# Moving the RMS-norm square sums off the matmul engine, and reordering the work around the first MLP block of each layer and the pool mapping

A Trainium2 kernel in raw Bass, reviewed for correctness before it was run.

## The reference

~~~python
import math
import jax, jax.numpy as jnp
from jax import lax
import numpy as np
D_MODEL = 1024
BATCH = 1
SEQ = 512
DEPTH = 2
N_MIXERS = 2
QK_DIM = 64
V_DIM = 2 * QK_DIM
N_HEADS = D_MODEL // V_DIM
ROPE_DIM = QK_DIM // 4
ROPE_THETA = 500000.0
Q_BLOCK = 128
POOL_WINDOWS = (2, 4, 8, 16)
N_POOL_GROUPS = len(POOL_WINDOWS)
POOL_GROUP = D_MODEL // N_POOL_GROUPS
D_FF = 4 * D_MODEL
EPS = 1e-6
LAMBDA_STD = 0.1
kernel_name = "hybrid_diffattn_multiscale_pool_encoder"
def rmsnorm(x, g):
    xf = x.astype(jnp.float32)
    y = xf * lax.rsqrt(jnp.mean(xf * xf, axis=-1, keepdims=True) + EPS) * g.astype(jnp.float32)
    return y.astype(x.dtype)
def lambda_init_fn(layer_idx):
    return 0.8 - 0.6 * math.exp(-0.3 * layer_idx)
def rope_tables(positions):
    inv_freq = ROPE_THETA ** (-jnp.arange(0, ROPE_DIM, 2, dtype=jnp.float32) / ROPE_DIM)
    ang = positions.astype(jnp.float32)[..., None] * inv_freq
    return jnp.cos(ang)[:, None], jnp.sin(ang)[:, None]
def partial_rope(x, cos, sin):
    half = ROPE_DIM // 2
    xf = x.astype(jnp.float32)
    x1, x2, xp = xf[..., :half], xf[..., half:ROPE_DIM], xf[..., ROPE_DIM:]
    rot = jnp.concatenate([x1 * cos - x2 * sin, x2 * cos + x1 * sin, xp], axis=-1)
    return rot.astype(x.dtype)
def diff_attention(h, cos, sin, w_qkv, w_o, q_gain, k_gain, lam_q1, lam_k1, lam_q2, lam_k2,
                   sub_gain, lambda_init):
    B, S, D = h.shape
    qkv = h @ w_qkv
    q, k, v = qkv[..., :D], qkv[..., D:2 * D], qkv[..., 2 * D:]
    q = q.reshape(B, S, N_HEADS, 2, QK_DIM).transpose(3, 0, 2, 1, 4)
    k = k.reshape(B, S, N_HEADS, 2, QK_DIM).transpose(3, 0, 2, 1, 4)
    v = v.reshape(B, S, N_HEADS, V_DIM).transpose(0, 2, 1, 3)
    q = partial_rope(rmsnorm(q, q_gain), cos, sin)
    k = partial_rope(rmsnorm(k, k_gain), cos, sin)
    scale = 1.0 / math.sqrt(QK_DIM)
    lam = (jnp.exp(jnp.sum(lam_q1.astype(jnp.float32) * lam_k1.astype(jnp.float32)))
           - jnp.exp(jnp.sum(lam_q2.astype(jnp.float32) * lam_k2.astype(jnp.float32)))
           + lambda_init)
    n_blk = S // Q_BLOCK
    qb = q.reshape(2, B, N_HEADS, n_blk, Q_BLOCK, QK_DIM).transpose(3, 0, 1, 2, 4, 5)
    def attend_block(q_blk):
        s = jnp.einsum('mbhqd,mbhkd->mbhqk', q_blk, k).astype(jnp.float32) * scale
        p = jax.nn.softmax(s, axis=-1)
        a = p[0] - lam * p[1]
        return jnp.einsum('bhqk,bhkv->bhqv', a.astype(v.dtype), v)
    o = lax.map(attend_block, qb)
    o = o.transpose(1, 2, 0, 3, 4).reshape(B, N_HEADS, S, V_DIM)
    o = rmsnorm(o, sub_gain) * (1.0 - lambda_init)
    o = o.transpose(0, 2, 1, 3).reshape(B, S, N_HEADS * V_DIM)
    return o @ w_o
def multiscale_pool(h, w_group, ch_scale):
    B, S, D = h.shape
    hf = h.astype(jnp.float32)
    cs = jnp.concatenate([jnp.zeros((B, 1, D), jnp.float32), jnp.cumsum(hf, axis=1)], axis=1)
    t = jnp.arange(S)
    pooled = []
    for g, w in enumerate(POOL_WINDOWS):
        lo = jnp.clip(t - w // 2, 0, S)
        hi = jnp.clip(t + w // 2, 0, S)
        csg = cs[..., g * POOL_GROUP:(g + 1) * POOL_GROUP]
        tot = jnp.take(csg, hi, axis=1) - jnp.take(csg, lo, axis=1)
        cnt = (hi - lo).astype(jnp.float32)[None, :, None]
        pooled.append(tot / cnt)
    mean = jnp.concatenate(pooled, axis=-1)
    diff = (mean - hf).astype(h.dtype).reshape(B, S, N_POOL_GROUPS, POOL_GROUP)
    y = jnp.einsum('bsgc,gcd->bsgd', diff, w_group).reshape(B, S, D)
    return y * ch_scale
def sqrelu_mlp(h, w1, w2):
    return jnp.square(jax.nn.relu(h @ w1)) @ w2
def setup_inputs(seed: int = 0) -> dict:
    key = jax.random.key(seed)
    ks = jax.random.split(key, 20)
    n_attn = (DEPTH + N_MIXERS - 1) // N_MIXERS
    n_pool = DEPTH // N_MIXERS
    f32 = jnp.float32
    nrm = lambda k, shape, s: jax.random.normal(k, shape, f32) * s
    x = jax.random.normal(ks[0], (BATCH, SEQ, D_MODEL), f32)
    offsets = jax.random.randint(ks[1], (BATCH, 1), 0, 4096, dtype=jnp.int32)
    positions = (offsets + jnp.arange(SEQ, dtype=jnp.int32)[None, :]).astype(jnp.int32)
    return {
        "x": x,
        "positions": positions,
        "norm_mix": 1.0 + nrm(ks[2], (DEPTH, D_MODEL), 0.05),
        "norm_mlp": 1.0 + nrm(ks[3], (DEPTH, D_MODEL), 0.05),
        "attn_w_qkv": nrm(ks[4], (n_attn, D_MODEL, 3 * D_MODEL), D_MODEL ** -0.5),
        "attn_w_o": nrm(ks[5], (n_attn, N_HEADS * V_DIM, D_MODEL), (N_HEADS * V_DIM) ** -0.5),
        "attn_q_gain": 1.0 + nrm(ks[6], (n_attn, QK_DIM), 0.05),
        "attn_k_gain": 1.0 + nrm(ks[7], (n_attn, QK_DIM), 0.05),
        "attn_lam_q1": nrm(ks[8], (n_attn, QK_DIM), LAMBDA_STD),
        "attn_lam_k1": nrm(ks[9], (n_attn, QK_DIM), LAMBDA_STD),
        "attn_lam_q2": nrm(ks[10], (n_attn, QK_DIM), LAMBDA_STD),
        "attn_lam_k2": nrm(ks[11], (n_attn, QK_DIM), LAMBDA_STD),
        "attn_sub_gain": 1.0 + nrm(ks[12], (n_attn, V_DIM), 0.05),
        "pool_w": nrm(ks[13], (n_pool, N_POOL_GROUPS, POOL_GROUP, POOL_GROUP), POOL_GROUP ** -0.5),
        "pool_scale": 0.5 + nrm(ks[14], (n_pool, D_MODEL), 0.05),
        "mlp_w1": nrm(ks[15], (DEPTH, D_MODEL, D_FF), D_MODEL ** -0.5),
        "mlp_w2": nrm(ks[16], (DEPTH, D_FF, D_MODEL), D_FF ** -0.5),
    }
def reference(x, positions, norm_mix, norm_mlp, attn_w_qkv, attn_w_o, attn_q_gain, attn_k_gain,
              attn_lam_q1, attn_lam_k1, attn_lam_q2, attn_lam_k2, attn_sub_gain,
              pool_w, pool_scale, mlp_w1, mlp_w2):
    cos, sin = rope_tables(positions)
    for i in range(DEPTH):
        j = i // N_MIXERS
        h = rmsnorm(x, norm_mix[i])
        if i % N_MIXERS == 0:
            y = diff_attention(h, cos, sin, attn_w_qkv[j], attn_w_o[j], attn_q_gain[j], attn_k_gain[j],
                               attn_lam_q1[j], attn_lam_k1[j], attn_lam_q2[j], attn_lam_k2[j],
                               attn_sub_gain[j], lambda_init_fn(i))
        else:
            y = multiscale_pool(h, pool_w[j], pool_scale[j])
        x = x + y.astype(x.dtype)
        h = rmsnorm(x, norm_mlp[i])
        x = x + sqrelu_mlp(h, mlp_w1[i], mlp_w2[i]).astype(x.dtype)
    return x
_drawn_inputs = setup_inputs
def setup_inputs(seed=0):
    import zlib
    import numpy as np
    out = dict(_drawn_inputs(seed))
    spreads = {}
    factors = {'attn_lam_k1': 8.0, 'attn_lam_q2': 8.0}
    for name, (base, spread) in spreads.items():
        noise = np.random.default_rng([zlib.crc32(name.encode()), seed]).standard_normal(out[name].shape)
        drawn = base * np.exp(spread * noise) if base else spread * noise
        out[name] = __import__('jax').numpy.asarray(drawn.astype(out[name].dtype))
    for name, factor in factors.items():
        out[name] = (out[name] * factor).astype(out[name].dtype)
    return out
~~~

## The kernel before

This version passed the check below.

Parts that the change does not touch are left out, as marked.

~~~python
import math
from contextlib import ExitStack
import numpy as np
import concourse.bass as bass
from concourse import mybir
F32 = mybir.dt.float32
F32R = mybir.dt.float32r
I32 = mybir.dt.int32
ALU = mybir.AluOpType
ACT = mybir.ActivationFunctionType
AX = mybir.AxisListType
P = 128
D = 1024
S = 512
DFF = 4096
QK = 64
VD = 128
NH = D // VD
ROPE = QK // 4
HALF = ROPE // 2
THETA = 500000.0
WINDOWS = (2, 4, 8, 16)
NG = len(WINDOWS)
GW = D // NG
EPS = 1e-6
NC = D // P
NT = S // P
BANK = 512
SLAB = 8 * BANK
PIECE = SLAB // 4
FB = 512
NB = DFF // FB
CH = FB // P
LAMBDA_INIT = 0.8 - 0.6 * math.exp(-0.3 * 0)
PAD = max(WINDOWS) // 2
BW = P + 2 * PAD
STEPS = NH * NT
PROJ = ((0, 0), (1, 0), (2, 0), (0, 1), (1, 1), (2, 1))
AHEAD = 3
SUMMED = 6
F_V, F_Y, F_END = 8, 12, 28
def y_filler(f):
    four, k = divmod(f - F_Y, 4)
    return ("w_o", "x")[k // 2], 2 * four + k % 2
def filler_steps():
    at = {(u // 2, u % 2): u * 11 // 16 for u in range(2 * F_V)}
    at |= {(F_V + u // 2, u % 2): 11 + u * 7 // 8 for u in range(2 * (F_Y - F_V))}
    w_o = ((18, 22), (20, 22), (24, 24), (25, 26), (27, 28), (28, 29), (31, 31), (32, 32))
    turned_x = (23, 23, 26, 27, 30, 30, 33, 33)
# ... lines 50 to 53 left out
FILL = filler_steps()
TAKE = {f: FILL[f, 1] + 1 for f in range(F_END)}
TAKE |= {f: max(TAKE[f], TAKE[F_V - 1] + 2) for f in range(F_V, F_Y)}
SPLIT = {4: (0, 1, 2, 3), 5: (5, 6, 7, 8), 6: (15, 16, 18, 19), 7: (27, 28, 29, 30), 8: (34, 34, 35, 35)}
LAST = STEPS + 6
MAP_BANKS = 2
# ... lines 60 to 70 left out
SIDE = side_turns()
SIDE_NO = {(what, n): k for k, (_, what, n) in enumerate(SIDE)}
EXTRA = {step: (what, n) for step, what, n in SIDE if step >= 0}
WO0 = 6
MLP0 = WO0 + 2
POOLS = MLP0 + NB
MLP1 = POOLS + 1
HALF_T = S // 2
A11, A12, A22, S1, S2, S3, S4 = "A11", "A12", "A22", "S1", "S2", "S3", "S4"
B11, B12, B21, B22, T1, T2, T3, T4 = "B11", "B12", "B21", "B22", "T1", "T2", "T3", "T4"
PRODUCTS = ((A11, B11), (S3, T3), (S2, T2), (S1, T1), (A12, B21), (S4, B22), (A22, T4))
NP = len(PRODUCTS)
P1, P7, P6, P5, P2, P3, P4 = range(NP)
PRODUCT_BANK = (4, 6, 0, 2, 4, 6, 2)
BANK_FREED = {P2: P1, P3: P7, P4: P5}
W2_ORDER = (B11, T1, T3, T2, B21, B22, T4)
W2_LO_ORDER = (B11, T3, T1, T2, B21, B22, T4)
PLAIN_ORDER = (B11, B12, B22, B21)
HI_HOME = {B11: 0, B21: 0, T3: 1, B22: 1, T2: 2, T4: 2, T1: 3}
PLAIN_HOME = {B11: 0, B12: 1, B21: 2, B22: 3}
PIECES = (B11, B12, B21, B22)
PIECE_FREED = {B11: P1, B12: P7, B21: P2, B22: P3}
T_ORDER = (T1, T3, T2, T4)
U_ORDER = (A11, S3, S2, S1, A12, S4, A22)
S_ORDER = (S3, S1, S2, S4)
UNITS = ((0, 0), (1, 0), (2, 0), (3, 0), (2, 1), (3, 1), (0, 1), (1, 1))
NU = len(UNITS)
SUM_HOME = {(0, 0): P2, (1, 0): P4, (1, 1): P1, (0, 1): P3}
def plain(b):
    return b % NB == NB - 1
def first(b):
    return b % NB == 0
def w1_slab(b):
# ... lines 104 to 117 left out
def build_trunk(nc, x, positions, norm_mix, norm_mlp, w_qkv, w_o, q_gain, k_gain, lam_q1, lam_k1,
                lam_q2, lam_k2, sub_gain, pool_w, pool_scale, w1, w2, out):
    ctx = ExitStack()
    with ctx:
# ... lines 122 to 143 left out
        def sem(name):
            return ctx.enter_context(nc.semaphore(name))
# ... lines 146 to 240 left out
        pair = [ctx.enter_context(nc.psum_tensor(f"pair{k}", [P, 2, BANK], F32)) for k in range(2)]
        bank = [pair[k // 2][:, k % 2, :] for k in range(4)]
        bank += [ctx.enter_context(nc.psum_tensor(f"bank{k}", [P, BANK], F32)) for k in range(4, 8)]
# ... lines 244 to 307 left out
        xt_turned = sem("xt_turned")
        xt_added = sem("xt_added")
        xo_turned = sem("xo_turned")
        xo_added = sem("xo_added")
        n_hi = sem("n_hi")
        n_lo = sem("n_lo")
        n_squared = sem("n_squared")
        n_summed = sem("n_summed")
        n_stat = sem("n_stat")
        n_v = sem("n_v")
        n_r = sem("n_r")
        n_diag = sem("n_diag")
        n_spread = sem("n_spread")
        n_rbc = sem("n_rbc")
        h1_ready = sem("h1_ready")
        z_done = sem("z_done")
        u_lo_done = sem("u_lo_done")
        zn_ready = sem("zn_ready")
        zn_hi_done = sem("zn_hi_done")
        zn_lo_done = sem("zn_lo_done")
# ... lines 328 to 384 left out
        def _(sp):
# ... lines 386 to 399 left out
            for t in range(NT):
                sp.dma_start(x_again[:, t, :], xv[:, t, :]).then_inc(x_again_loaded[t], 16)
            def load_w1(b, ks):
                for k in ks:
                    load(w1_slab(b), k, w1_piece(b, k))
            def load_pool(ks):
                for k in ks:
                    load(POOLS, k, piece(POOLS, k), 2 * GW)
            def load_w2(b):
                for n in PIECES:
                    if b == 0:
                        sp.wait_ge(wo_ready, 2 * NC)
                    elif first(b):
                        sp.wait_ge(y_ready, y_at(b))
                    else:
                        sp.wait_ge(y_ready, y_at(b - 1) + 2 * PIECE_FREED[n] + 2)
                    sp.dma_start(w2_raw[n][:], w2_piece(b, n)).then_inc(w2_loaded[n], 16)
            load_w1(0, range(4))
            load_w1(1, range(4))
# ... lines 419 to 442 left out
        def _(pool):
            g = nc.gpsimd
            links = [0]
            def link(ins):
                links[0] += 1
                ins.then_inc(pool_chain, 1)
                pool.wait_ge(pool_chain, links[0])
            g.memset(minus_half[:], -0.5).then_inc(consts, 1)
            g.memset(ones[:], 1.0).then_inc(consts, 1)
            link(g.memset(ident[:], 0.0))
            g.affine_select(out=ident[:], in_=ident[:], compare_op=ALU.not_equal, fill=1.0, base=0,
                            pattern=[[-1, P]], channel_multiplier=1).then_inc(consts, 1)
            pool.wait_ge(consts, 1)
            for i in range(HALF):
                freq = g.memset(inv_freq[:, i:i + 1], float(np.float32(THETA ** (-2.0 * i / ROPE))))
            link(freq)
            T = [ropet[:, n, :] for n in range(16)]
            ang, whole, rem, low, turns_, part, cnt = T[4], T[5], T[6], T[7], T[8], T[9], T[10]
            MAGIC = 1.5 * 2.0 ** 23
            TWO_PI = 2.0 * math.pi
            LIMIT = 3.1415925
# ... lines 464 to 473 left out
            def angle_digits():
                pool.wait_ge(pos_loaded, 16)
                link(g.tensor_copy(posf[:], posi[:]))
                link(g.tensor_tensor(ang.rearrange("p (t i) -> p t i", i=HALF),
# ... lines 478 to 506 left out
            def rope_tables():
                pool.wait_ge(rope_act, 1)
                pool.wait_ge(rope_loaded, 16 * 2)
                for n in range(2):
                    for table, src in ((rope_s[n], T[2]), (rope_c[n], T[3])):
# ... lines 512 to 520 left out
            angle_reduced()
            pool.wait_ge(v_done, 1)
            g.tensor_tensor(in_r[:], in_v[:], minus_half[:, 0:NT], ALU.pow).then_inc(r_done, 1)
            rope_tables()
            def qk_square(n):
                pool.wait_ge(qk_copied, n + 1)
                if n >= 2:
                    pool.wait_ge(qk_v_done, n - 1)
                g.tensor_tensor(qsq[n % 2][:], qs[n % 4][:], qs[n % 4][:], ALU.mult).then_inc(qk_squared, 1)
            def qk_root(n):
                pool.wait_ge(qk_v_done, n + 1)
                if n >= 2:
                    pool.wait_ge(qk_ready, n - 1)
                root = g.tensor_tensor(qk_r[:, n % 2, :], qk_v[:, n % 2, :], minus_half[:], ALU.pow)
                if n >= 2 * NT:
# ... lines 536 to 546 left out
            for i in range(LAST + 1):
                if i >= 7 and (i - 7) % NT == 0:
                    h = (i - 7) // NT
                    pool.wait_ge(o_kept, 2 * h + 2)
                    if h:
                        pool.wait_ge(o_v_done, h)
                    g.tensor_tensor(osq[:], oc[:, h % 2, :], oc[:, h % 2, :], ALU.mult).then_inc(o_squared, 1)
                if i >= 8 and (i - 8) % NT == 0:
                    h = (i - 8) // NT
                    pool.wait_ge(o_v_done, h + 1)
                    link(g.tensor_tensor(o_r[:], o_v[:], minus_half[:, 0:NT], ALU.pow))
                    o_tile = oc[:, h % 2, :].rearrange("p (t d) -> p t d", t=NT)
                    g.tensor_tensor(o_tile, o_tile, o_r[:].unsqueeze(2).to_broadcast([P, NT, VD]), ALU.mult)\
                        .then_inc(o_normed, 1)
                for f in range(F_V):
                    if TAKE[f] + 1 == i:
                        qk_root(2 * NT + f)
                for f in range(F_V):
                    if TAKE[f] == i:
                        qk_square(2 * NT + f)
            def norm_sums(m):
                for c in range(SUMMED):
                    pool.wait_ge(n_squared, NC * m + c + 1)
                    if c == 0:
                        if m:
                            pool.wait_ge(n_stat, NT * m)
                        continue
                    first_sum = nsq[:, 0, :] if c == 1 else nsum[:]
                    if c >= 2:
                        pool.wait_ge(n_summed, (SUMMED - 1) * m + c - 1)
                    g.tensor_tensor(nsum[:], first_sum, nsq[:, c % 4, :], ALU.add).then_inc(n_summed, 1)
            def norm_root(m):
                pool.wait_ge(n_v, m + 1)
                g.tensor_tensor(st_r[:, 0:NT], st_v[:, 0:NT], minus_half[:, 0:NT], ALU.pow).then_inc(n_r, 1)
            def w2_sum(b, n):
                if n == T1:
                    pool.wait_ge(w2_loaded[B11], 16 * (b + 1))
                    pool.wait_ge(w2_loaded[B12], 16 * (b + 1))
                    if not first(b):
                        pool.wait_ge(y_ready, y_at(b - 1) + 2 * P3 + 2)
                    one, two = B12, B11
                elif n == T3:
                    pool.wait_ge(w2_loaded[B22], 16 * (b + 1))
                    pool.wait_ge(t_done, t_at(b) + 1)
                    one, two = B22, B12
                elif n == T2:
                    one, two = B22, T1
                else:
                    pool.wait_ge(w2_loaded[B21], 16 * (b + 1))
                    pool.wait_ge(t_done, t_at(b) + 3)
                    if not first(b):
                        pool.wait_ge(y_ready, y_at(b - 1) + 2 * P4 + 2)
                    one, two = T2, B21
                g.tensor_tensor(w2_raw[n][:], w2_raw[one][:], w2_raw[two][:], ALU.subtract).then_inc(t_done, 1)
# ... lines 601 to 620 left out
                    b0, b1, cols = reach(t)
                    part_f, part_hi = band_f[:, band_tile(t), cols], band_hi[:, gi, band_tile(t), cols]
                    link(g.tensor_tensor(part_f, part_f, inv_cnt[:, b0:b1], ALU.mult))
                    link(g.tensor_copy(part_hi, part_f))
                    if t in (0, NT - 1):
                        link(g.tensor_tensor(band_lo[:, gi, t // (NT - 1), cols], part_f, f32(part_hi), ALU.subtract))
                g.memset(st_v[:, 7:8], 0.0).then_inc(band_ready, 1)
            norm_sums(0)
            w2_sum(0, T1)
            norm_root(0)
            w2_sum(0, T3)
            w2_sum(0, T2)
            w2_sum(0, T4)
            for b in range(1, NB - 1):
                for n in T_ORDER:
                    w2_sum(b, n)
                if b <= NG:
                    band(b - 1)
            norm_sums(1)
            norm_root(1)
            w2_sum(NB, T1)
            w2_sum(NB, T3)
            norm_sums(2)
            w2_sum(NB, T2)
            w2_sum(NB, T4)
            norm_root(2)
            for b in range(NB + 1, 2 * NB - 1):
                for n in T_ORDER:
                    w2_sum(b, n)
        @block.scalar
        def _(act):
            a = nc.scalar
            with nc.allow_non_contiguous_dma("input gain as columns and positions, a few KB"):
                act.dma_start(in_col[:], norm_mix[0].rearrange("(c p) -> p c", p=P)).then_inc(in_col_loaded, 16)
                act.dma_start(posi[:], positions.rearrange("a (t p) -> p (a t)", p=P)).then_inc(pos_loaded, 16)
            def split_hi(s, k, slot):
# ... lines 657 to 665 left out
                last.then_inc(w_hi_done, 1)
            def w1_hi(b, k):
                act.wait_ge(raw_loaded[k], w1_slab(b) * 16 + 16)
                if k < 2:
                    act.wait_ge(up_piece, 2 * (b - 1) + k + 1)
                else:
                    act.wait_ge(h1_ready, CH * b)
                a.activation(w_hi[0][:, k * PIECE:(k + 1) * PIECE], raw[k][:], ACT.Copy).then_inc(w_hi_done, 1)
            def pool_w_hi(k):
                act.wait_ge(raw_loaded[k], POOLS * 16 + 16)
                act.wait_ge(y_ready, y_at(NB - 1))
                a.activation(pw_hi[:, k, :], raw[k][:, 0:2 * GW], ACT.Copy).then_inc(w_hi_done, 1)
            def w2_hi(b, n):
                if n in PIECES:
                    act.wait_ge(w2_loaded[n], 16 * (b + 1))
# ... lines 681 to 801 left out
            def norm_ready(m, c):
                done, count = ((wo_added, NC), (xt_added, 0), (pool_added, 0))[m]
                act.wait_ge(done, count + c + 1)
            def norm_hi(m, c):
                norm_ready(m, c)
                a.activation(hT_hi[:, c, :], xT[:, c, :], ACT.Copy, scale=gcol[:, m, c:c + 1]).then_inc(n_hi, 1)
            def norm_square(m, c):
                norm_ready(m, c)
                if c >= 4:
                    act.wait_ge(n_summed, (SUMMED - 1) * m + max(1, c - 4))
                elif m:
                    act.wait_ge(n_stat, NT * m)
                a.activation(nsq[:, c % 4, :], xT[:, c, :], ACT.Square).then_inc(n_squared, 1)
            for c in range(NC):
                norm_tile(0, c)
            def spread_copy(m):
                act.wait_ge(n_spread, m + 1)
                a.activation(r_bc[:], bank[(6 + 4 * m) % 8][:], ACT.Copy).then_inc(n_rbc, 1)
            def square(b, f):
                act.wait_ge(z_done, b * CH + f + 1)
                a.activation(u_raw[:, f, :], u_raw[:, f, :], ACT.Square).then_inc(u_done, 1)
            def part_hi(b, n):
                if n in S_ORDER:
                    act.wait_ge(s_done, s_at(b) + S_ORDER.index(n) + 1)
                else:
                    act.wait_ge(u_done, CH * b + (2 if n == A11 else CH))
                a.activation(u_part_hi[n], u_part[n], ACT.Copy).then_inc(u_hi_done, 1)
            def norm_diag(layer):
                act.wait_ge(n_r, 2 * layer + 1)
                for t in range(NT):
                    a.activation(diag[:, t * P:(t + 1) * P], ident[:], ACT.Copy, scale=st_r[:, t:t + 1]).then_inc(n_diag, 1)
            def up_phase(b):
                if first(b):
                    if b:
                        w2_hi(b, T3)
                        w2_hi(b, T2)
                        w1_hi(b + 1, 0)
                    norm_diag(b // NB)
                    if b == 0:
                        w1_hi(b + 1, 0)
                        w2_hi(b, T3)
                    w1_hi(b + 1, 1)
                    spread_copy(b // NB)
                else:
                    w2_hi(b, T3)
                    w1_hi(b + 1, 0)
                    w2_hi(b, T2)
                    w1_hi(b + 1, 1)
                square(b, 0)
                square(b, 1)
                part_hi(b, A11)
                part_hi(b, S3)
                if b == 0:
                    w2_hi(b, T2)
                square(b, 2)
                square(b, 3)
            def down_phase(b):
                part_hi(b, S2)
                part_hi(b, S1)
                w2_hi(b, B21)
                part_hi(b, A12)
                part_hi(b, S4)
                w2_hi(b, B22)
                part_hi(b, A22)
                w2_hi(b, T4)
                w1_hi(b + 1, 2)
                w1_hi(b + 1, 3)
# ... lines 869 to 873 left out
            def plain_up(b):
# ... lines 875 to 881 left out
                for f in range(CH):
                    square(b, f)
                    act.wait_ge(u_done, b * CH + f + 1)
                    a.activation(u_hi[:, f, :], u_raw[:, f, :], ACT.Copy).then_inc(u_hi_done, 1)
            w2_hi(0, B11)
# ... lines 887 to 899 left out
            def pool_hi(gi):
                act.wait_ge(zn_ready, gi + 1)
                if gi >= 2:
                    act.wait_ge(pooled, 2 * (gi - 1))
# ... lines 904 to 923 left out
        def _(dve):
# ... lines 925 to 937 left out
            def split_lo(s, k, slot):
# ... lines 939 to 949 left out
                last.then_inc(w_lo_done, 1)
            def w1_lo(b, k):
                split_lo(w1_slab(b), k, 0)
            def pool_w_lo(k):
                dve.wait_ge(w_hi_done, POOLS * 4 + k + 1)
                v.tensor_tensor(pw_lo[:, k, :], raw[k][:, 0:2 * GW], f32(pw_hi[:, k, :]), ALU.subtract)\
                    .then_inc(w_lo_done, 1)
            def w2_low(b, n):
                if plain(b):
                    home, order = PLAIN_HOME[n], PLAIN_ORDER
                else:
                    home, order = HI_HOME[n], W2_ORDER
                    if n != T3:
                        dve.wait_ge(t_done, t_at(b) + {B11: 1, T1: 3, T2: 4, B21: 4, B22: 3, T4: 4}[n])
                dve.wait_ge(w2_hi_done, w2_at(b) + order.index(n) + 1)
                v.tensor_tensor(w2_lo[n][:], w2_raw[n][:], f32(b_hi[home][:]), ALU.subtract).then_inc(w2_lo_done, 1)
# ... lines 966 to 970 left out
            dve.wait_ge(sq_done, NT)
            v.tensor_scalar(in_v[:], in_ss[:], 1.0 / D, EPS, ALU.mult, ALU.add).then_inc(v_done, 1)
            def finish_columns():
                dve.wait_ge(lam_act, 1)
# ... lines 975 to 1045 left out
            def maxima(i):
                dve.wait_ge(scored, i + 1)
                if i >= 2:
                    dve.wait_ge(exp_done, 2 * (i - 1))
                v.tensor_reduce(nmax[:, i % 2, :], pair[0][:], AX.X, ALU.max, negate=True).then_inc(max_done, 1)
            def o_keep(n):
                h, pair = divmod(n, 2)
# ... lines 1053 to 1065 left out
            def combine(i):
                q = i % 2
                dve.wait_ge(mix_known, i + 1)
                v.scalar_tensor_tensor(probs[q][:, 0, :], probs[q][:, 1, :], mixc[:, q, :], probs[q][:, 0, :],
                                       ALU.mult, ALU.add).then_inc(a_done, 1)
            for i in range(LAST + 1):
                if i - 1 in EXTRA:
# ... lines 1073 to 1095 left out
                if i >= 7 and (i - 7) % NT == 0:
# ... lines 1097 to 1101 left out
                    if h:
                        dve.wait_ge(o_normed, h)
                    v.scalar_tensor_tensor(o_v[:], o_ss[:], 1.0 / VD, o_sq[:], ALU.mult, ALU.add).then_inc(o_v_done, 1)
                for f in range(F_V):
                    if TAKE[f] + 1 == i:
# ... lines 1107 to 1113 left out
            def add_wo(c):
                dve.wait_ge(wo_ready, NC + c + 1)
                dve.wait_ge(wo_added, c + 1)
                v.tensor_tensor(xT[:, c, :], y_part[:, c, :], bank[c][:], ALU.add).then_inc(wo_added, 1)
            def norm_lo(m, c):
                dve.wait_ge(n_hi, NC * m + c + 1)
                v.scalar_tensor_tensor(hT_lo[:, c, :], xT[:, c, :], gcol[:, m, c:c + 1], f32(hT_hi[:, c, :]),
                                       ALU.mult, ALU.subtract).then_inc(n_lo, 1)
            dve.wait_ge(pv_done, STEPS)
            for c in range(NC):
# ... lines 1124 to 1127 left out
            def norm_v(m):
                dve.wait_ge(n_stat, NT * (m + 1))
                v.tensor_scalar(st_v[:, 0:NT], bank[(7 + 4 * ((m + 1) // 2)) % 8][:, 0:NT], 1.0 / D, EPS, ALU.mult, ALU.add)\
                    .then_inc(n_v, 1)
            def hidden(b, f):
                dve.wait_ge(h1_ready, b * CH + f + 1)
                v.scalar_tensor_tensor(u_raw[:, f, :], up_bank(b, f)[:], 0.0, r_bc[:], ALU.max, ALU.mult)\
                    .then_inc(z_done, 1)
            def part_sum(b, n):
                done = s_at(b) + S_ORDER.index(n)
                if n == S3:
                    dve.wait_ge(u_done, CH * b + 2)
                    one, two, op = A11, "A21", ALU.subtract
                elif n == S1:
                    dve.wait_ge(u_done, CH * b + CH)
                    one, two, op = "A21", A22, ALU.add
                elif n == S2:
# ... lines 1145 to 1155 left out
            def gather(b, idx, tt):
# ... lines 1157 to 1159 left out
                dst = acc[idx][:, tt, :]
                if first(b):
                    last = v.tensor_copy(dst, src)
                else:
                    dve.wait_ge(y_added, y_at(b - 1) + done)
                    last = v.tensor_tensor(dst, dst, src, ALU.add)
                last.then_inc(y_added, 1)
            def up_phase(b):
                if first(b):
                    norm_v(2 * (b // NB))
                    w2_low(b, B11)
                    if b:
                        w2_low(b, T3)
                        w2_low(b, T1)
                        w2_low(b, T2)
                        w1_lo(b + 1, 0)
                    else:
                        w1_lo(b + 1, 0)
                        w2_low(b, T3)
                    w1_lo(b + 1, 1)
                    dve.wait_ge(n_rbc, b // NB + 1)
                    hidden(b, 0)
                else:
                    w1_lo(b, 2)
                    w1_lo(b, 3)
                    w2_low(b, B11)
                    w2_low(b, T3)
                    w2_low(b, T1)
                    w1_lo(b + 1, 0)
                    w2_low(b, T2)
                    hidden(b, 0)
                    w1_lo(b + 1, 1)
                hidden(b, 1)
                part_sum(b, S3)
                part_lo(b, A11)
                if b == 0:
                    w2_low(b, T1)
                hidden(b, 2)
                part_lo(b, S3)
                hidden(b, 3)
                if b == 0:
                    w2_low(b, T2)
            def down_phase(b):
                part_sum(b, S1)
                part_sum(b, S2)
                part_sum(b, S4)
                part_lo(b, S2)
                gather(b, P1, 0)
                part_lo(b, S1)
                gather(b, P1, 1)
                w2_low(b, B21)
                part_lo(b, A12)
                gather(b, P7, 0)
# ... lines 1213 to 1222 left out
            def sums(b):
                def combine_sums(dst, one, two, op=ALU.add):
                    return v.tensor_tensor(acc[dst][:], acc[one][:], acc[two][:], op)
                dve.wait_ge(y_added, y_at(b))
# ... lines 1227 to 1251 left out
            def finish_unit(b, n):
# ... lines 1253 to 1255 left out
                dst = sum_part(UNITS[n])
                v.tensor_tensor(dst, dst, bank[(4 + n % 4 + 4 * (b // NB)) % 8][:], ALU.add).then_inc(y_added, 1)
            def add_turned(c):
                dve.wait_ge(xt_turned, c + 1)
                v.tensor_tensor(xT[:, c, :], xT[:, c, :], bank[c % 4][:], ALU.add).then_inc(xt_added, 1)
            def add_old(n):
                dve.wait_ge(xo_turned, n + 1)
                dst = sum_part(UNITS[n])
                v.tensor_tensor(dst, dst, bank[4 + n % 4][:], ALU.add).then_inc(xo_added, 1)
            for b in range(NB - 1):
                up_phase(b)
# ... lines 1267 to 1291 left out
                add_turned(c)
                if c:
                    norm_lo(1, c - 1)
            finish_unit(b, 5)
            norm_lo(1, 3)
            finish_unit(b, 6)
            finish_unit(b, 7)
            for c in range(4, NC):
                add_turned(c)
            for c in range(4, NC):
                norm_lo(1, c)
            def pool_lo(gi):
                for t in range(NT):
                    dve.wait_ge(zn_hi_done, NT * gi + (t | 1) + 1)
                    if gi >= 2:
                        dve.wait_ge(pooled, 2 * (gi - 1))
                    v.scalar_tensor_tensor(zn_lo[:, gi % 2, t, :],
                                           bank[(2 * gi + t // 2 + 4) % 8][:, t % 2 * GW:(t % 2 + 1) * GW],
                                           st_r[:, t:t + 1], f32(zn_hi[:, gi % 2, t, :]),
                                           ALU.mult, ALU.subtract).then_inc(zn_lo_done, 1)
            def pool_add(c):
                dve.wait_ge(pooled, c + 1)
                v.scalar_tensor_tensor(xT[:, c, :], bank[(c + 4) % 8][:], gcol[:, 3, c:c + 1], xT[:, c, :],
                                       ALU.mult, ALU.add).then_inc(pool_added, 1)
            norm_v(1)
            dve.wait_ge(n_r, 2)
# ... lines 1318 to 1350 left out
        def _(pe):
            def mm(o, lhsT, rhs, start=False, stop=False, **kw):
                return nc.tensor.matmul(o, lhsT, rhs, start=start, stop=stop, **kw)
            def three(o, lh, ll, rh, rl_, start, stop):
# ... lines 1355 to 1497 left out
            for i in range(LAST):
# ... lines 1499 to 1522 left out
                if i == STEPS + 3:
                    w_o_rest(range(4), (2,))
                    pe.wait_ge(wo_added, NC)
                    w_o_rest((6, 7), (0, 1, 2))
                if i in EXTRA and i >= STEPS:
                    turn(*EXTRA[i])
            def up_part(b, f, c):
                cols = slice(c * FB + f * P, c * FB + (f + 1) * P)
                return three(up_bank(b, f)[:], w_hi[0][:, cols], w_lo[0][:, cols], hT_hi[:, c, :], hT_lo[:, c, :],
                             c == 0, c == NC - 1)
            def up_last(b, f):
                for c in range(4, NC):
                    if f == 0 and c % 2 == 0:
                        pe.wait_ge(w_lo_done, 4 * w1_slab(b) + c // 2 + 1)
                    last = up_part(b, f, c)
                last.then_inc(h1_ready, 1)
            def up(b):
                for k in range(2):
                    pe.wait_ge(w_lo_done, 4 * w1_slab(b) + k + 1)
                    for f in range(CH):
                        if k == 0:
                            idx, tt = ((P6, 0), (P6, 1), (P4, 0), (P4, 1))[f]
                            pe.wait_ge(y_added, y_at(b - 1) + 2 * idx + tt + 1)
                        up_part(b, f, 2 * k)
# ... lines 1547 to 1550 left out
            def first_tiles(b, cs):
                m = 2 * (b // NB)
                for c in cs:
                    pe.wait_ge(n_lo, NC * m + c + 1)
                    if c % 2 == 0:
                        pe.wait_ge(w_lo_done, 4 * w1_slab(b) + c // 2 + 1)
                    for f in range(min(c + 1, CH)):
                        for c2 in range(c + 1) if f == c else (c,):
                            last = up_part(b, f, c2)
                            if f == CH - 1 and c2 % 2:
                                last.then_inc(up_piece, 1)
                            if c == CH - 1 and c2 in (0, c):
                                if f < CH - 1 or c2 == 0:
                                    stat(m, f)
            def first_last(b):
                pe.wait_ge(n_lo, NC * 2 * (b // NB) + NC)
                up_last(b, 0)
                spread(b // NB)
                for f in range(1, CH):
                    up_last(b, f)
            def products(b):
                for idx, (left, right) in enumerate(PRODUCTS):
                    hi, lo = u_part_hi[left], u_part_lo[left]
                    for tt in range(2):
                        if tt == 0:
                            pe.wait_ge(w2_lo_done, w2_at(b) + W2_LO_ORDER.index(right) + 1)
                            pe.wait_ge(u_lo_done, u_at(b) + U_ORDER.index(left) + 1)
                        if idx in BANK_FREED:
                            pe.wait_ge(y_added, y_at(b) + 2 * BANK_FREED[idx] + tt + 1)
                        dst = bank[(PRODUCT_BANK[idx] + tt + 4 * (b // NB)) % 8]
# ... lines 1581 to 1584 left out
                        last.then_inc(y_ready, 1)
            def unit(b, n, ks=range(CH)):
                t, nh = UNITS[n]
                dst = bank[(4 + n % 4 + 4 * (b // NB)) % 8]
# ... lines 1589 to 1605 left out
                unit(b, 1, (3,))
            pe.wait_ge(o_kept, 2 * NH)
            w_o_rest((5,), (0, 1, 2))
            w_o_rest(range(4), (3,))
            pe.wait_ge(side_lo_done, len(SIDE))
            w_o_rest((4,), (0, 1, 2, 3))
            w_o_rest((5, 6, 7), (3,))
            def stat(m, t):
                if t == 0:
                    pe.wait_ge(n_squared, NC * (m + 1))
                    pe.wait_ge(n_summed, (SUMMED - 1) * (m + 1))
                dst, cols = bank[(7 + 4 * ((m + 1) // 2)) % 8][:, t:t + 1], slice(t * P, (t + 1) * P)
                mm(dst, nsum[:, cols], ones[:, 0:1], start=True)
                for c in range(SUMMED, NC):
                    last = mm(dst, nsq[:, c % 4, cols], ones[:, 0:1], stop=c == NC - 1)
                last.then_inc(n_stat, 1)
            def spread(n):
                pe.wait_ge(n_diag, NT * (n + 1))
                mm(bank[(6 + 4 * n) % 8][:], ones[:], diag[:], start=True, stop=True).then_inc(n_spread, 1)
            def turn_unit(n):
                t, nh = UNITS[n]
                pe.wait_ge(y_added, y_at(NB - 1) + n + 1)
                src = sum_part((t, nh))
                for cc in range(4):
                    if n == 4:
                        pe.wait_ge(xt_added, cc + 1)
                    last = nc.tensor.transpose(bank[cc][:, t * P:(t + 1) * P], src[:, cc * P:(cc + 1) * P], ident[:])
                    if n in (3, NU - 1):
                        last.then_inc(xt_turned, 1)
            def turn_old(n):
                t, nh = UNITS[n]
                if n < 4:
                    pe.wait_ge(z_done, CH * (2 * NB - 1) + n + 1)
                else:
                    pe.wait_ge(xo_added, n - 3)
                for cc in range(4):
                    last = nc.tensor.transpose(bank[4 + n % 4][:, cc * P:(cc + 1) * P],
                                               xT[:, 4 * nh + cc, t * P:(t + 1) * P], ident[:])
                last.then_inc(xo_turned, 1)
            def pool_map(gi):
                for t in range(NT):
                    for c in range(2):
                        if t == 0:
                            if c == 0:
                                pe.wait_ge(w_lo_done, 4 * POOLS + gi + 1)
                            pe.wait_ge(n_lo, NC + 2 * gi + c + 1)
                        cols = slice(t * P, (t + 1) * P)
                        wc = slice(c * GW, (c + 1) * GW)
                        last = three(bank[(2 * gi + t // 2 + 4) % 8][:, t % 2 * GW:(t % 2 + 1) * GW],
                                     hT_hi[:, 2 * gi + c, cols], hT_lo[:, 2 * gi + c, cols],
                                     pw_hi[:, gi, wc], pw_lo[:, gi, wc], c == 0, c == 1)
                last.then_inc(zn_ready, 1)
            def windows(c):
                gi = c // 2
                dst = bank[(c + 4) % 8]
                for t in range(NT):
                    b0, b1, cols = reach(t)
                    zc = slice(c % 2 * P, (c % 2 + 1) * P)
                    mm(dst[:, b0:b1], zn_hi[:, gi % 2, t, zc], band_hi[:, gi, band_tile(t), cols], start=t == 0,
                       skip_group_check=True)
                    if t in (0, NT - 1):
                        mm(dst[:, b0:b1], zn_hi[:, gi % 2, t, zc], band_lo[:, gi, t // (NT - 1), cols],
                           skip_group_check=True)
                    last = mm(dst[:, b0:b1], zn_lo[:, gi % 2, t, zc], band_hi[:, gi, band_tile(t), cols],
                              stop=t == NT - 1, skip_group_check=True)
# ... lines 1671 to 1684 left out
            turn_unit(2)
            unit(b, 4)
            turn_unit(3)
            unit(b, 5)
            unit(b, 6)
            turn_unit(4)
            turn_unit(5)
            unit(b, 7)
            turn_unit(6)
            pool_map(0)
            turn_unit(7)
            pool_map(1)
            for t in range(NT):
                stat(1, t)
            pool_map(2)
            pe.wait_ge(band_ready, NG)
            for gi in range(NG):
                if gi == 3:
                    first_tiles(NB, range(2))
                pe.wait_ge(zn_lo_done, NT * (gi + 1))
                windows(2 * gi)
                windows(2 * gi + 1)
# ... lines 1707 to 1724 left out
_INS = ["x", "positions", "norm_mix", "norm_mlp", "attn_w_qkv", "attn_w_o", "attn_q_gain", "attn_k_gain",
        "attn_lam_q1", "attn_lam_k1", "attn_lam_q2", "attn_lam_k2", "attn_sub_gain", "pool_w", "pool_scale",
        "mlp_w1", "mlp_w2"]
_ONE_LAYER = {"attn_w_qkv", "attn_w_o", "attn_q_gain", "attn_k_gain", "attn_lam_q1", "attn_lam_k1",
              "attn_lam_q2", "attn_lam_k2", "attn_sub_gain", "pool_w", "pool_scale"}
def kernel(**inputs):
# ... lines 1731 to 1734 left out
    for name in _INS:
        a = np.ascontiguousarray(inputs[name])
        arrays[f"in_{name}"] = a
        ap = nc.dram_tensor(f"in_{name}", a.shape, mybir.dt.from_np(a.dtype), kind="ExternalInput").ap()
        args.append(ap[0] if name in _ONE_LAYER else ap)
    args.append(nc.dram_tensor("out", (1, S, D), F32, kind="ExternalOutput").ap())
# ... lines 1741 to 1744 left out
~~~

## The change

The change finishes the sums of squares for the three later norms on the vector-type engines, so that each `stat` is one matmul per token tile instead of three. `SUMMED` and `ADDED` give each norm its own number of GpSimd additions, and for the middle norm VectorE adds the last squares in `rest_of_sum`. The w2 work of the first block is put in one order for both layers, `stat(2, t)` moves into `up_last`, and the waits on `n_lo` become one per chunk. `pool_map(0)` is split around `turn_unit(7)`, and a few spare transposes keep TensorE busy before `stat(1, t)`.

~~~diff
--- before.py
+++ after.py
@@ -36,9 +36,10 @@
 BW = P + 2 * PAD
 STEPS = NH * NT
 PROJ = ((0, 0), (1, 0), (2, 0), (0, 1), (1, 1), (2, 1))
 AHEAD = 3
-SUMMED = 6
+SUMMED = (8, 5, 8)
+ADDED = (0, 7, 11, 18)
 F_V, F_Y, F_END = 8, 12, 28
 def y_filler(f):
     four, k = divmod(f - F_Y, 4)
     return ("w_o", "x")[k // 2], 2 * four + k % 2
@@ -313,8 +314,10 @@
         n_lo = sem("n_lo")
         n_squared = sem("n_squared")
         n_summed = sem("n_summed")
         n_stat = sem("n_stat")
+        pool_rest = sem("pool_rest")
+        pool_total = sem("pool_total")
         n_v = sem("n_v")
         n_r = sem("n_r")
         n_diag = sem("n_diag")
         n_spread = sem("n_spread")
@@ -405,9 +408,9 @@
             def load_pool(ks):
                 for k in ks:
                     load(POOLS, k, piece(POOLS, k), 2 * GW)
             def load_w2(b):
-                for n in PIECES:
+                for n in (B11, B12, B22, B21) if b == 0 else PIECES:
                     if b == 0:
                         sp.wait_ge(wo_ready, 2 * NC)
                     elif first(b):
                         sp.wait_ge(y_ready, y_at(b))
@@ -564,17 +567,17 @@
                 for f in range(F_V):
                     if TAKE[f] == i:
                         qk_square(2 * NT + f)
             def norm_sums(m):
-                for c in range(SUMMED):
+                for c in range(SUMMED[m]):
                     pool.wait_ge(n_squared, NC * m + c + 1)
                     if c == 0:
                         if m:
                             pool.wait_ge(n_stat, NT * m)
                         continue
                     first_sum = nsq[:, 0, :] if c == 1 else nsum[:]
                     if c >= 2:
-                        pool.wait_ge(n_summed, (SUMMED - 1) * m + c - 1)
+                        pool.wait_ge(n_summed, ADDED[m] + c - 1)
                     g.tensor_tensor(nsum[:], first_sum, nsq[:, c % 4, :], ALU.add).then_inc(n_summed, 1)
             def norm_root(m):
                 pool.wait_ge(n_v, m + 1)
                 g.tensor_tensor(st_r[:, 0:NT], st_v[:, 0:NT], minus_half[:, 0:NT], ALU.pow).then_inc(n_r, 1)
@@ -626,10 +629,10 @@
                         link(g.tensor_tensor(band_lo[:, gi, t // (NT - 1), cols], part_f, f32(part_hi), ALU.subtract))
                 g.memset(st_v[:, 7:8], 0.0).then_inc(band_ready, 1)
             norm_sums(0)
             w2_sum(0, T1)
+            w2_sum(0, T3)
             norm_root(0)
-            w2_sum(0, T3)
             w2_sum(0, T2)
             w2_sum(0, T4)
             for b in range(1, NB - 1):
                 for n in T_ORDER:
@@ -640,11 +643,11 @@
             norm_root(1)
             w2_sum(NB, T1)
             w2_sum(NB, T3)
             norm_sums(2)
+            norm_root(2)
             w2_sum(NB, T2)
             w2_sum(NB, T4)
-            norm_root(2)
             for b in range(NB + 1, 2 * NB - 1):
                 for n in T_ORDER:
                     w2_sum(b, n)
         @block.scalar
@@ -807,9 +810,9 @@
                 a.activation(hT_hi[:, c, :], xT[:, c, :], ACT.Copy, scale=gcol[:, m, c:c + 1]).then_inc(n_hi, 1)
             def norm_square(m, c):
                 norm_ready(m, c)
                 if c >= 4:
-                    act.wait_ge(n_summed, (SUMMED - 1) * m + max(1, c - 4))
+                    act.wait_ge(n_summed, ADDED[m] + max(1, c - 4))
                 elif m:
                     act.wait_ge(n_stat, NT * m)
                 a.activation(nsq[:, c % 4, :], xT[:, c, :], ACT.Square).then_inc(n_squared, 1)
             for c in range(NC):
@@ -831,16 +834,11 @@
                 for t in range(NT):
                     a.activation(diag[:, t * P:(t + 1) * P], ident[:], ACT.Copy, scale=st_r[:, t:t + 1]).then_inc(n_diag, 1)
             def up_phase(b):
                 if first(b):
-                    if b:
-                        w2_hi(b, T3)
-                        w2_hi(b, T2)
-                        w1_hi(b + 1, 0)
+                    w2_hi(b, T3)
                     norm_diag(b // NB)
-                    if b == 0:
-                        w1_hi(b + 1, 0)
-                        w2_hi(b, T3)
+                    w1_hi(b + 1, 0)
                     w1_hi(b + 1, 1)
                     spread_copy(b // NB)
                 else:
                     w2_hi(b, T3)
@@ -850,9 +848,9 @@
                 square(b, 0)
                 square(b, 1)
                 part_hi(b, A11)
                 part_hi(b, S3)
-                if b == 0:
+                if first(b):
                     w2_hi(b, T2)
                 square(b, 2)
                 square(b, 3)
             def down_phase(b):
@@ -1167,16 +1165,11 @@
             def up_phase(b):
                 if first(b):
                     norm_v(2 * (b // NB))
                     w2_low(b, B11)
-                    if b:
-                        w2_low(b, T3)
-                        w2_low(b, T1)
-                        w2_low(b, T2)
-                        w1_lo(b + 1, 0)
-                    else:
-                        w1_lo(b + 1, 0)
-                        w2_low(b, T3)
+                    w2_low(b, T3)
+                    w2_low(b, T1)
+                    w1_lo(b + 1, 0)
                     w1_lo(b + 1, 1)
                     dve.wait_ge(n_rbc, b // NB + 1)
                     hidden(b, 0)
                 else:
@@ -1191,14 +1184,12 @@
                     w1_lo(b + 1, 1)
                 hidden(b, 1)
                 part_sum(b, S3)
                 part_lo(b, A11)
-                if b == 0:
-                    w2_low(b, T1)
                 hidden(b, 2)
                 part_lo(b, S3)
                 hidden(b, 3)
-                if b == 0:
+                if first(b):
                     w2_low(b, T2)
             def down_phase(b):
                 part_sum(b, S1)
                 part_sum(b, S2)
@@ -1297,8 +1288,18 @@
             finish_unit(b, 6)
             finish_unit(b, 7)
             for c in range(4, NC):
                 add_turned(c)
+            def rest_of_sum():
+                for k, c in enumerate((6, 7)):
+                    dve.wait_ge(n_squared, NC + c + 1)
+                    if k:
+                        dve.wait_ge(pool_rest, k)
+                    v.tensor_tensor(nsq[:, 1, :], nsq[:, 1, :], nsq[:, c % 4, :], ALU.add).then_inc(pool_rest, 1)
+                dve.wait_ge(n_summed, ADDED[2])
+                dve.wait_ge(pool_rest, 2)
+                v.tensor_tensor(nsum[:], nsum[:], nsq[:, 1, :], ALU.add).then_inc(pool_total, 1)
+            rest_of_sum()
             for c in range(4, NC):
                 norm_lo(1, c)
             def pool_lo(gi):
                 for t in range(NT):
@@ -1533,8 +1534,13 @@
             def up_last(b, f):
                 for c in range(4, NC):
                     if f == 0 and c % 2 == 0:
                         pe.wait_ge(w_lo_done, 4 * w1_slab(b) + c // 2 + 1)
+                    if f == 0 and first(b):
+                        pe.wait_ge(n_lo, NC * 2 * (b // NB) + c + 1)
+                        if b and c == NC - 1:
+                            for t in range(NT):
+                                stat(2, t)
                     last = up_part(b, f, c)
                 last.then_inc(h1_ready, 1)
             def up(b):
                 for k in range(2):
@@ -1558,17 +1564,16 @@
                         for c2 in range(c + 1) if f == c else (c,):
                             last = up_part(b, f, c2)
                             if f == CH - 1 and c2 % 2:
                                 last.then_inc(up_piece, 1)
-                            if c == CH - 1 and c2 in (0, c):
+                            if b == 0 and c == CH - 1 and c2 in (0, c):
                                 if f < CH - 1 or c2 == 0:
                                     stat(m, f)
             def first_last(b):
-                pe.wait_ge(n_lo, NC * 2 * (b // NB) + NC)
-                up_last(b, 0)
-                spread(b // NB)
-                for f in range(1, CH):
+                for f in range(CH):
                     up_last(b, f)
+                    if f == b // NB:
+                        spread(b // NB)
             def products(b):
                 for idx, (left, right) in enumerate(PRODUCTS):
                     hi, lo = u_part_hi[left], u_part_lo[left]
                     for tt in range(2):
@@ -1611,15 +1616,14 @@
             w_o_rest((4,), (0, 1, 2, 3))
             w_o_rest((5, 6, 7), (3,))
             def stat(m, t):
                 if t == 0:
-                    pe.wait_ge(n_squared, NC * (m + 1))
-                    pe.wait_ge(n_summed, (SUMMED - 1) * (m + 1))
+                    if m == 1:
+                        pe.wait_ge(pool_total, 1)
+                    else:
+                        pe.wait_ge(n_summed, ADDED[m + 1])
                 dst, cols = bank[(7 + 4 * ((m + 1) // 2)) % 8][:, t:t + 1], slice(t * P, (t + 1) * P)
-                mm(dst, nsum[:, cols], ones[:, 0:1], start=True)
-                for c in range(SUMMED, NC):
-                    last = mm(dst, nsq[:, c % 4, cols], ones[:, 0:1], stop=c == NC - 1)
-                last.then_inc(n_stat, 1)
+                mm(dst, nsum[:, cols], ones[:, 0:1], start=True, stop=True).then_inc(n_stat, 1)
             def spread(n):
                 pe.wait_ge(n_diag, NT * (n + 1))
                 mm(bank[(6 + 4 * n) % 8][:], ones[:], diag[:], start=True, stop=True).then_inc(n_spread, 1)
             def turn_unit(n):
@@ -1641,10 +1645,13 @@
                 for cc in range(4):
                     last = nc.tensor.transpose(bank[4 + n % 4][:, cc * P:(cc + 1) * P],
                                                xT[:, 4 * nh + cc, t * P:(t + 1) * P], ident[:])
                 last.then_inc(xo_turned, 1)
-            def pool_map(gi):
-                for t in range(NT):
+            def keep_warm(n):
+                for _ in range(n):
+                    nc.tensor.transpose(bank[3][:, 0:P], ident[:], ident[:])
+            def pool_map(gi, ts=range(NT)):
+                for t in ts:
                     for c in range(2):
                         if t == 0:
                             if c == 0:
                                 pe.wait_ge(w_lo_done, 4 * POOLS + gi + 1)
@@ -1653,9 +1660,10 @@
                         wc = slice(c * GW, (c + 1) * GW)
                         last = three(bank[(2 * gi + t // 2 + 4) % 8][:, t % 2 * GW:(t % 2 + 1) * GW],
                                      hT_hi[:, 2 * gi + c, cols], hT_lo[:, 2 * gi + c, cols],
                                      pw_hi[:, gi, wc], pw_lo[:, gi, wc], c == 0, c == 1)
-                last.then_inc(zn_ready, 1)
+                if ts[-1] == NT - 1:
+                    last.then_inc(zn_ready, 1)
             def windows(c):
                 gi = c // 2
                 dst = bank[(c + 4) % 8]
                 for t in range(NT):
@@ -1690,11 +1698,13 @@
             turn_unit(4)
             turn_unit(5)
             unit(b, 7)
             turn_unit(6)
-            pool_map(0)
+            pool_map(0, (0, 1))
             turn_unit(7)
+            pool_map(0, (2, 3))
             pool_map(1)
+            keep_warm(8)
             for t in range(NT):
                 stat(1, t)
             pool_map(2)
             pe.wait_ge(band_ready, NG)
~~~

## The check

The check is the build for the chip, then a run in the instruction-level simulator with its race detector on. The run must end, and the outputs must be finite and agree with the reference within bounds. The ways it can end:

A. it passes
B. a data race: two accesses to the same memory (SBUF, PSUM or DRAM) that nothing orders, a PSUM bank conflict among them
C. a semaphore race: a wait that different increments can meet, or an increment or clear that is not ordered with a wait and can change what the wait sees
D. deadlock or hang: instructions wait on each other for ever, whether the build finds the cycle, the simulator stops, or the run times out
E. NaN or inf turns up in an output or on the way
F. wrong values: finite, but they differ from the reference by more than the check allows
G. a read of memory that was never written or still holds another tile's data, or an access out of bounds
H. the build refuses the kernel: no space, an operand or instruction that the hardware rules do not allow, or a check of the builder such as low-precision accumulation
I. the chip stops the program with an error

## The review, before the run

**Least trusted: `keep_warm(8)` and bank 3.** It issues `nc.tensor.transpose(bank[3][:, 0:P], ident[:], ident[:])` with no wait of its own. Bank 3 is live at that point. `turn_unit(7)` fills the last columns of banks 0 to 3 and raises `xt_turned` to 8. VectorE then runs `add_turned(4..7)`, and `add_turned(7)` reads all of `bank[7 % 4]`, which is bank 3.

What TensorE waits for between `turn_unit(7)` and `keep_warm`:
- `pool_map(0, (2, 3))` never has `t == 0`, so it waits for nothing.
- `pool_map(1)` waits for `n_lo >= NC + 2*1 + c + 1`, at most 12. VectorE reaches 12 at `norm_lo(1, 3)`, which it runs before `finish_unit(b, 6)` and so before `add_turned(4..7)`.
- `pool_map(1)` also waits for `w_lo_done >= 4 * POOLS + 2`. No `pool_w_lo` stands between `add_turned(4)` and `norm_v(1)`. `norm_v(1)` itself needs `stat(1)`, which follows `pool_map(1)`. So that increment also comes before the adds.
- The `y_added` wait in `turn_unit(7)` covers `finish_unit(7)` only.

Nothing therefore orders the read in `add_turned(7)` before the first spare transpose. The old code was safe: its first write to bank 3 here was `stat(1, 0)`, behind `n_squared >= 16`. That implies `xt_added >= 8`. The new `stat(1)` is equally safe behind `pool_total`, but `keep_warm` runs ahead of that wait.

By estimate, 36 matmuls of 256 columns take about 3.8 µs, while four 512-column VectorE adds from PSUM take about 2.6 µs. The values may well come out right in a run. That is timing, not order. The Trainium skill's PSUM page says a TensorE write and a VectorE read of one bank and quadrant at once is an unarbitrated collision.

**Counts of `n_summed`: safe.** `norm_sums` adds 7, 4 and 7, which gives the totals 7, 11 and 18 in `ADDED`. For m=1, squares 5, 6 and 7 stay in slots 1, 2 and 3 for VectorE.

**Slots of `nsq`: safe.** Square c≥4 waits for `ADDED[m] + max(1, c - 4)`, which covers the addition that read square c−4.

**`rest_of_sum`: safe.** It waits for `n_squared` 15 and 16, chains through `pool_rest`, and waits for `n_summed >= 11` before changing `nsum`. `pool_total` orders `stat(1)` behind it. Layer 1's squares and sums wait for `n_stat >= 8`.

**`stat`: safe apart from the above.** `n_summed` 7 or 18 implies that all eight squares are done. Each norm still raises `n_stat` by four. `stat(2)` writes bank 3 while the open group of `up_last(NB, 0)` is in another bank, and `pool_add(7)` has finished by then.

**Deadlock: none found.**
- GpSimd does T1, T3 and then `norm_root(0)`. T3 needs only its load and T1. The new load order brings B22 before B21.
- In layer 1, `norm_root(2)` waits for `norm_v(2)`, which precedes VectorE's wait on T2 in `w2_low(b, T1)`.
- `stat(2)` needs w1 pieces 2 and 3 of block NB. VectorE makes them before `up_phase(NB)`.
- `spread(1)` after f=1 needs `n_diag`, which depends on the stats already issued at f=0.

**w2 order: safe.** ScalarE does T3 then T2, as in `W2_ORDER`. VectorE does B11, T3, T1, T2, as in `W2_LO_ORDER`.

**Split `pool_map`: safe.** Only the call ending at t=3 raises `zn_ready`. Banks 4 to 7 are freed by the `y_added` waits in `turn_unit`.

**Shapes and numerics: safe.** The transposes are fp32 into fp32. The sums are fp32 of positive terms. `stat(1)` overwrites its four columns with `start=True`, so the spare data does not reach `norm_v(1)`.

Chances: A 13, B 78, C 2, D 3, E 0.5, F 2, G 1, H 0.5, I 0.
Forecast: B.

## The result

The version failed with a data race.

~~~text
PsumBankConflict: PSUM bank conflict (core 0): PE WRITE(pair1) and the earlier DVE READ(pair1) both use PSUM bank 3, partitions 0-31, and nothing orders them: the earlier instruction is DVE instruction #766 and engine PE is only synchronized with DVE instructions through #762. Two engines may not access one 2048-byte PSUM bank within the same 32-partition quadrant at the same time, reads included and whether or not their bytes overlap (here partitions 0-127 on DVE and 0-127 on PE): the bank is one single-ported RAM per partition and the hardware does not arbitrate. On trn2 the NEFF runs to completion and NRT reports TRAINIUM_NC_ERROR_TYPE_PSUM_COLLISION (NRT_EXEC_COMPLETED_WITH_ERR, code 1004), a colliding read can return corrupted data and a colliding Activation or DVE write is mostly dropped; measured for every pairing of a PE write, an Activation read or write and a DVE read or write in one block, clean across quadrants and across banks. Order the two with a semaphore wait, or put them on different banks. (neuron-cc's scheduler fences such pairs, in a pass concourse does not run; Tile serializes the accesses to each PSUM bank.)
Prior Instruction I-4533 : DVE TensorTensor wait:S[xt_turned]>=8 out=[dt.float32@s_xT_57_set+3584:[[4096, 128], [1, 512]]] in=[dt.float32@s_xT_57_set+3584:[[4096, 128], [1, 512]], dt.float32@pair1_set+512:[[1024, 128], [1, 512]]] op=AluOpType.add  update:S[xt_added]++1
Current Instruction I-9034 :  PE Matmult out=[dt.float32@pair1_set+512:[[1024, 128], [1, 128]]] in=[dt.float32@s_ident_141_set:[[128, 128], [1, 128]], dt.float32@s_ident_141_set:[[128, 128], [1, 128]]] start_tensor_calc=True stop_tensor_calc=True is_transpose=True tile_size=(128, 128) tile_position=(0, 0) 
~~~

## The repair

A later version passed the same check. Against the failing version:

~~~diff
--- before.py
+++ after.py
@@ -1641,20 +1641,21 @@
                 if n < 4:
                     pe.wait_ge(z_done, CH * (2 * NB - 1) + n + 1)
                 else:
                     pe.wait_ge(xo_added, n - 3)
                 for cc in range(4):
                     last = nc.tensor.transpose(bank[4 + n % 4][:, cc * P:(cc + 1) * P],
                                                xT[:, 4 * nh + cc, t * P:(t + 1) * P], ident[:])
                 last.then_inc(xo_turned, 1)
             def keep_warm(n):
+                pe.wait_ge(xt_added, NC)
                 for _ in range(n):
-                    nc.tensor.transpose(bank[3][:, 0:P], ident[:], ident[:])
+                    nc.tensor.transpose(bank[2][:, 0:P], ident[:], ident[:])
             def pool_map(gi, ts=range(NT)):
                 for t in ts:
                     for c in range(2):
                         if t == 0:
                             if c == 0:
                                 pe.wait_ge(w_lo_done, 4 * POOLS + gi + 1)
                             pe.wait_ge(n_lo, NC + 2 * gi + c + 1)
                         cols = slice(t * P, (t + 1) * P)
                         wc = slice(c * GW, (c + 1) * GW)
~~~

## Why

**The fault.** The change adds `keep_warm`, which writes PSUM bank 3 while VectorE may still be reading that bank. The one instruction in its loop is `nc.tensor.transpose(bank[3][:, 0:P], ident[:], ident[:])`, with no wait in front. TensorE now runs `turn_unit(7)`, `pool_map(0, (2, 3))`, `pool_map(1)` and `keep_warm(8)`, in that order.

**The two instructions.** The earlier one waits for `xt_turned>=8`, updates `xt_added` and works at `s_xT_57_set+3584`. 3584 is 7 × 512, so it is `add_turned(7)`. Its PSUM operand is `pair1_set+512`, the second half of pair 1, which is `bank[7 % 4]`, bank 3. The later one is a transpose with `s_ident_141_set` for both inputs and 128 columns of the same bank as output. In the printed code only `keep_warm` issues that.

**Why nothing orders them.** On VectorE the code order is `finish_unit(b, 7)`, then `add_turned(4)` to `add_turned(7)`, one instruction each. If `add_turned(7)` is #766, then `finish_unit(b, 7)` is #762. That matches "only synchronized with DVE instructions through #762". The link is the wait in `turn_unit(7)`, `pe.wait_ge(y_added, y_at(NB - 1) + n + 1)`.

After it TensorE learns nothing newer about VectorE:
- `pool_map(0, (2, 3))` skips the `t == 0` waits.
- `pool_map(1)` waits for `n_lo` up to 8 + 2 + 1 + 1 = 12, which `norm_lo(1, 3)` reaches before `finish_unit(b, 6)`.
- Its `w_lo_done` wait asks for `4 * POOLS + 2`. No printed VectorE line from `add_turned(4)` to `norm_v(1)` raises that semaphore.

The wait that would have helped sits in `stat(1, 0)`, on `pool_total`. It comes after `keep_warm` in TensorE's order.

**Before the change.** The first write to bank 3 in this stretch was `stat(1, 0)`, behind `n_squared >= 16`. `norm_square(1, 7)` waits for `xt_added >= 8`, so that write was ordered after all eight adds.

**The repair.** `pe.wait_ge(xt_added, NC)` removes the fault. Each `add_turned(c)` raises `xt_added` by one on completion, so 8 means that `add_turned(7)` has finished reading. This is a true order, not a way past the checker. It closes no cycle: the last four adds need `xt_turned` at 5 to 8, which `turn_unit(7)` supplies before `keep_warm`.

The move from `bank[3]` to `bank[2]` does not cure this race. Alone it should fail the same way (not run), since `add_turned(6)` reads bank 2 and by the count is #765, also past #762. With the wait in place, bank 3 looks usable too (not run): the next accesses to it are the `stat(1, t)` writes on TensorE, and `norm_v(1)` reads it only after `n_stat`.

**Not part of the fault.** The `SUMMED` and `ADDED` counts, `rest_of_sum`, the w2 order, the moved `stat(2, t)` and the moved `spread` are untouched by the repair, which passed.

**Not settled.** Why bank 2 was preferred is not shown. Nor is it shown whether the failing version's values were wrong, or whether the spare transposes still keep TensorE busy enough once they wait for the adds.

## On a chip

It can do harm on a chip if the two accesses overlap: the Trainium skill's PSUM page says that a TensorE write and a VectorE read of one bank and quadrant at once are not arbitrated, raise PSUM_COLLISION and mostly return wrong data to the reader. By the code, a transpose that ran ahead of the read would also replace columns 0 to 127 of bank 3, the first token tile of chunk 7, with the identity. Whether they overlap in practice depends on timing that no run above shows.

## The review in hindsight

The review was right in letter and place. The deciding step was to walk TensorE's program from `turn_unit(7)` to `keep_warm(8)` and ask of each wait which VectorE instruction it proves finished. It noted that the second half of the split `pool_map(0)` has no `t == 0` trip, put a number on the `n_lo` wait (12) and found that value reached before the last four adds. Its sentence "The `y_added` wait in `turn_unit(7)` covers `finish_unit(7)` only" agrees with the tool's #762.

It also kept order apart from time. Its estimate had the adds finishing before the transposes, and it did not take that for safety. The two durations are rough estimates that no run above confirms, but the forecast did not rest on them.

## What to carry to other kernels

A filler matmul or transpose whose result nobody uses still writes a PSUM bank, so treat its destination like any other output: find the last access of that bank, read or write, by each other engine and the wait that proves it done. When work is inserted ahead of an existing wait, check whether that wait was what protected the bank. Moving the write to another bank helps only if the other engines' last accesses of that bank are already ordered, and an estimate that the reader will have finished is not an order.
